# A change to a kernel

A Trainium2 kernel in Tile. Each change is traced through the code before it is run; then its result is given, and at the end why.

## The inputs

From the reference program:

~~~python
D_MODEL = 1024
BATCH = 1
SEQ = 256
DEPTH = 2
HEAD_DIM = 64
DIL_PAIRS = ((128, 1), (512, 4), (2048, 16))
N_DIL_GROUPS = len(DIL_PAIRS)
DIL_HEADS_PER_GROUP = 4
DIL_HEADS = N_DIL_GROUPS * DIL_HEADS_PER_GROUP
SB_HEADS = 4
DIL_WIDTH = DIL_HEADS * HEAD_DIM
SB_WIDTH = SB_HEADS * HEAD_DIM
DIL_OUT_WIDTH = DIL_HEADS_PER_GROUP * HEAD_DIM
N_BRANCHES = 2
IN_COLS = 3 * DIL_WIDTH + 3 * SB_WIDTH + N_BRANCHES * D_MODEL
D_FF = 2816
CONV_WIDTH = 3
ROPE_THETA = 500000.0
ROPE_DIM = HEAD_DIM // 4
Q_BLOCK = 128
NORM_EPS = 1e-5
MAX_POS_OFFSET = 4096
MASK_VALUE = -1e30
DEPTH_2 = 1
D_MIX = D_MODEL
GDN_WIDTH = D_MIX // 2
GDN_HEAD_DIM = 128
GDN_HEADS = GDN_WIDTH // GDN_HEAD_DIM
GDN_CHUNK = 64
LRU_WIDTH = D_MIX - GDN_WIDTH
LRU_BLOCKS = 8
LRU_BLOCK_DIM = LRU_WIDTH // LRU_BLOCKS
LRU_C = 8.0
CONV_WIDTH_2 = 4
D_FF_2 = 4 * D_MODEL
EPS = 1e-6
SPLIT_SIZES = (3 * GDN_WIDTH, GDN_WIDTH, GDN_HEADS, GDN_HEADS, LRU_WIDTH, LRU_WIDTH)
IN_COLS_2 = sum(SPLIT_SIZES)
def setup_inputs(seed=0):
    out = dict(first_inputs(seed))
    for name, value in second_inputs(seed + 1).items():
        if name != "x":
            out[name + "_2"] = value
    return out
def setup_inputs(seed=0):
    import zlib
    import numpy as np
    out = dict(_drawn_inputs(seed))
    spreads = {}
    factors = {'conv_b': 3.338,
     'norm_mix_w_2': 3.584,
     'gdn_norm_w_2': 18.183,
     'lru_conv_b_2': 10.263,
     'lru_gate_a_b_2': 200.0,
     'lru_gate_x_b_2': 64.0,
     'norm_mlp_w_2': 11.406,
     'final_norm_w_2': 21.888}
    for name, (base, spread) in spreads.items():
        noise = np.random.default_rng([zlib.crc32(name.encode()), seed]).standard_normal(out[name].shape)
        drawn = base * np.exp(spread * noise) if base else spread * noise
        out[name] = __import__('jax').numpy.asarray(drawn.astype(out[name].dtype))
    for name, factor in factors.items():
        out[name] = (out[name] * factor).astype(out[name].dtype)
    return out
~~~

## The kernel

This version passes the check below. Parts that the changes do not touch are left out, as marked.

~~~python
import math
from contextlib import ExitStack
import numpy as np
import concourse.bass as bass
import concourse.tile as tile
from concourse import mybir
F32 = mybir.dt.float32
F32R = mybir.dt.float32r
BF = mybir.dt.bfloat16
I32 = mybir.dt.int32
AF = mybir.ActivationFunctionType
OP = mybir.AluOpType
PSUM = bass.MemoryType.PSUM
P = 128
T = 256
KB = 8
L = 2
NFF = 22
NUP = 11
# ... lines 20 to 33 left out
VOFF, NV = _vec_layout()
# ... lines 35 to 39 left out
BUFS = {"a": 2, "ps": 4, "g": 4}
COFF = {"ident": 0, "ones": 128, "perm": 256, "gt": 384}
NCST = 512
def kernel_body(tc, I, O, tap=lambda *a: None, upto=99):
    nc = tc.nc
    V, S, PE, G = nc.vector, nc.scalar, nc.tensor, nc.gpsimd
    ctx = ExitStack()
    with ctx:
        cst = ctx.enter_context(tc.tile_pool(name="cst", bufs=1))
        rawp = ctx.enter_context(tc.tile_pool(name="raw", bufs=3))
        hip = ctx.enter_context(tc.tile_pool(name="hi", bufs=7))
        lop = ctx.enter_context(tc.tile_pool(name="lo", bufs=7))
# ... lines 52 to 68 stand in the diff
        gtm = cf[:, 384:512]
        def vc(name, j=0, n=1):
            o = VOFF[name][0] + j
            return vec[:, o:o + n]
# ... lines 73 to 81 stand in the diff
                lo = lop.tile([P, 1024], F32R, name="wl")
                S.activation(h, raw[:, j:j + 1024], AF.Copy)
# ... lines 84 to 104 stand in the diff
            for kb in range(KB):
                wh, wl = w(kb)
                for t in range(2):
                    c = slice(128 * t, 128 * t + 128)
                    o = ps[t]
                    PE.matmul(o, xh[:, kb, c], wh, start=kb == 0, stop=False, skip_group_check=True)
                    PE.matmul(o, xl[:, kb, c], wh, start=False, stop=False, skip_group_check=True)
                    PE.matmul(o, xh[:, kb, c], wl, start=False, stop=kb == KB - 1, skip_group_check=True)
            return ps
        class Norm:
            def __init__(self, tag="acc"):
                self.acc = nrm.tile([P, 2, T], F32, name="acc", tag=tag, bufs=1)
# ... lines 117 to 129 left out
        def rsqrt_cols(v, n):
            yi = nrm.tile([P, n], I32, name="yi", tag="yi", bufs=2)
            y = nrm.tile([P, n], F32, name="y", tag="y", bufs=4)
            t = nrm.tile([P, n], F32, name="t", tag="yt", bufs=2)
            V.tensor_scalar(yi, v.bitcast(I32), 1, None, op0=OP.arith_shift_right)
            V.tensor_scalar(yi, yi, -1.0, float(0x5f3759df), op0=OP.mult, op1=OP.add)
            cur = yi.bitcast(F32)
            for _ in range(3):
                V.scalar_tensor_tensor(t, cur, 1.0, cur, op0=OP.mult, op1=OP.mult)
                V.scalar_tensor_tensor(t, t, -0.5, v, op0=OP.mult, op1=OP.mult)
# ... lines 140 to 168 stand in the diff
        def split(h, lo, src):
            S.activation(h, src, AF.Copy)
            V.tensor_tensor(lo, src, h.bitcast(F32), op=OP.subtract)
# ... lines 172 to 188 stand in the diff
            V.tensor_scalar(a, a, vc("inv_freq"), None, op0=OP.mult)
            V.tensor_scalar(k, a, 1.0 / (2 * math.pi), 12582912.0, op0=OP.mult, op1=OP.add)
            V.tensor_scalar(k, k, -12582912.0, None, op0=OP.add)
# ... lines 192 to 194 left out
            for c in (c1, c2, c3):
# ... lines 196 to 206 stand in the diff
        x = [x]
        def gate_chunk(l, c, Gt, xh, xl, rb2):
            ps = mm_feat(chunk_w(I["w_in"][l, 6 + c]), xh, xl)
            for j in range(2):
                V.tensor_tensor(Gt[:, j], ps[j], rb2, op=OP.mult)
        def layer1(l, xh, xl, nm):
            with tc.tile_pool(name="gt", bufs=1) as gt:
# ... lines 214 to 216 left out
                yB = gt.tile([P, 2, T], F32R, name="yBh")
# ... lines 218 to 224 stand in the diff
                    skT = at.tile([P, 2, 2, T], F32, name="skT")
                    vt = at.tile([P, 2, 1024], F32, name="vt")
                    G.memset(kT[0:64, :, 1], 0.0)
                    G.memset(kT[64:128, :, 0], 0.0)
                    G.memset(skT[0:64, :, 1], 0.0)
# ... lines 230 to 243 stand in the diff
                            S.activation(q0, ps[j], AF.Copy)
                            pp = aps.tile([P, 2, T], F32, name="pp", tag="a", bufs=2)
                            PE.matmul(pp, perm, q0, start=True, stop=True)
# ... lines 247 to 250 left out
                            if mb < 6:
                                V.tensor_tensor(qT[:, mb:mb + 2], t1, t2, op=OP.add)
                            else:
# ... lines 254 to 275 stand in the diff
                                     bufs=2 if t == 0 else 1)
                        for h in range(4):
                            PE.matmul(z[:, h], sqT[:, h // 2, 128 * t:128 * t + 128],
# ... lines 279 to 308 stand in the diff
                        for h2 in range(2):
                            h = 2 * m + h2
                            r = slice(64 * h2, 64 * h2 + 64)
# ... lines 312 to 320 left out
                    for h in range(4):
                        p0 = at.tile([P, 3, T], F32, name="p0", tag="p0", bufs=2)
                        p1 = at.tile([P, 3, 128], F32, name="p1", tag="p1", bufs=2)
                        for t in range(2):
# ... lines 325 to 327 left out
                            for g in range(3):
                                hd = 4 * g + h
                                PE.matmul(s_[:, g], qT[:, hd // 2, 128 * t:128 * t + 128],
                                          kT[:, hd // 2, hd % 2, 0:n],
                                          start=True, stop=True,
                                          skip_group_check=True)
                            sm = at.tile([P, 3, n], F32, name="sm", tag="t4", bufs=4)
                            st = at.tile([P, 4], F32, name="st", tag="st", bufs=4)
# ... lines 336 to 342 stand in the diff
                            for s in range(t + 1):
                                pT = aps.tile([P, 3, 128], F32, name="pT", tag="a", bufs=2)
# ... lines 345 to 369 left out
                    tap(f"yB{l}", yB)
                with tc.tile_pool(name="mx", bufs=1, reuse_waits="tile") as mx, \
                        tc.tile_pool(name="mps", bufs=2, space=PSUM, reuse_waits="tile") as mps:
# ... lines 373 to 382 stand in the diff
                    ml = mx.tile([P, KB, T], F32R, name="ml")
                    for m in range(KB):
# ... lines 385 to 396 left out
                    for c in range(2):
                        w = chunk_w(I["w_out"][l, c])
                        ps = mm_feat(w, mh, ml)
                        residual(ps, 4 * c, nm, nxh, nxl, "norm_ffn", l * 8)
            tap(f"xm{l}", x[0])
# ... lines 402 to 411 stand in the diff
                        for kb in range(2):
# ... lines 413 to 421 stand in the diff
                    y = ff.tile([P, 2, T], F32, name="cy")
                    for j in range(2):
                        f = l * 66 + (2 * c + j) * 3
                        S.activation(y[:, j], au[:, j, 2:], AF.Identity, scale=vc("conv_w", f + 2),
                                     bias=vc("conv_b", l * 22 + 2 * c + j))
# ... lines 427 to 443 stand in the diff
                    for j in range(4):
                        residual_pair(acc[j], 2 * j, nm, xh, xl, "norm_mix", (l + 1) * 8)
# ... lines 446 to 457 left out
        def residual(ps, m, nm, nxh, nxl, gain, o):
            for j in range(2):
                residual_pair(ps[j], m + 2 * j, nm, nxh, nxl, gain, o)
# ... lines 461 to 468 left out
        V.tensor_tensor(g12, vc("norm_final", 0, 8), vc("norm_mix_w_2", 0, 8), op=OP.mult)
# ... lines 470 to 475 left out
        def conv4(src, name, i, bias, out):
            o = 4 * i
            S.activation(out, src[:, 3:], AF.Identity, scale=vc(name, o + 3), bias=bias)
            for k in range(3):
                V.scalar_tensor_tensor(out, src[:, k:k + T], vc(name, o + k), out, op0=OP.mult, op1=OP.add)
        def rsqrt_wide(pool, ps, scale, eps, tags=("rv", "ry", "rt")):
            v = pool.tile([P, 512], F32, name="rv", tag=tags[0])
# ... lines 483 to 490 stand in the diff
            return y
        with tc.tile_pool(name="pp", bufs=1) as pp, \
                tc.tile_pool(name="gps", bufs=4, space=PSUM, reuse_waits="tile") as gps:
            def bank(shape):
                return gps.tile(shape, F32, name="g", tag="g", bufs=4)
# ... lines 496 to 501 left out
            wbh = pp.tile([P, 64], F32R, name="wbh")
            wbl = pp.tile([P, 64], F32R, name="wbl")
            split(wbh, wbl, wba)
# ... lines 505 to 524 stand in the diff
            mh = pp.tile([P, KB, T], F32R, name="mh")
            ml = pp.tile([P, KB, T], F32R, name="ml")
            zs = pp.tile([P, 4, T], F32, name="zs")
            sc = pp.tile([P, 64], F32, name="sc")
            beta = sc[:, 0:8].rearrange("p (b h) -> p b h", b=2)
            gneg = sc[:, 8:16].rearrange("p (b h) -> p b h", b=2)
            sp8 = sc[:, 16:20]
# ... lines 532 to 546 stand in the diff
                        V.tensor_tensor(pad[:, :, 3:], ps[j], rb2, op=OP.mult)
# ... lines 548 to 556 stand in the diff
                s12 = sc[:, 24:36]
                V.tensor_tensor(s12[:, 0:8].rearrange("p (b h) -> p b h", b=2), pt[:, :, 4:8],
                                vc("dt_bias", 0, 4)[:, None, :].to_broadcast([P, 2, 4]), op=OP.add)
# ... lines 560 to 568 stand in the diff
                V.tensor_tensor(lw, lw, u, op=OP.subtract)
                V.scalar_tensor_tensor(lw, s12, 0.0, lw, op0=OP.max, op1=OP.add)
# ... lines 571 to 580 stand in the diff
                for i in range(4):
# ... lines 582 to 593 left out
                Em = g1.tile([P, 4, 384], F32, name="Em")
                for h in range(4):
                    d = bank([P, 384])
                    for b in range(2):
                        lg = g1.tile([P, P], F32, name="lg", tag="lg", bufs=4)
                        V.tensor_scalar(lg, gtm, gneg[:, b, h:h + 1], None, op0=OP.mult)
                        if b == 0:
                            PE.matmul(d[:, 0:256], lg, incl, start=True, stop=False, skip_group_check=True)
                            PE.matmul(d[:, 128:256], gneg[:, 1, h:h + 1].to_broadcast([P, P]),
                                      incl[:, 0:128], start=False, stop=True, skip_group_check=True)
# ... lines 604 to 610 stand in the diff
                tap("Em", Em)
# ... lines 612 to 627 left out
            with tc.tile_pool(name="g2", bufs=1, reuse_waits="tile") as g2:
# ... lines 629 to 641 left out
                for n in range(1, 7):
                    for b in range(2):
                        dg = NP_[:, :, 256 * b:256 * b + 128]
                        py = bank([P, 4, P])
                        for h in range(4):
                            PE.matmul(py[:, h], dg[:, h], W[b][:, h], start=True, stop=True,
                                      skip_group_check=True)
                        Y = g2.tile([P, 4, P], F32, name="Y", tag="Y" + "ab"[b])
# ... lines 650 to 664 stand in the diff
                for b in range(2):
                    pu = bank([P, 4, P])
# ... lines 667 to 670 left out
                    if b == 0:
# ... lines 672 to 678 left out
                        V.tensor_tensor(R, VV[:, 1], px, op=OP.subtract)
                    V.tensor_tensor(ut, pu, beta[:, b, :, None].to_broadcast([P, 4, P]), op=OP.mult)
# ... lines 681 to 686 stand in the diff
                    V.memset(pad[:, :, 0:3], 0.0)
                    V.tensor_tensor(pad[:, :, 3:], ps[j], rb2, op=OP.mult)
# ... lines 689 to 693 left out
                for j, bn in enumerate(("lru_gate_a_b_2", "lru_gate_x_b_2")):
                    g_ = g2.tile([P, 4, T], F32, name=f"lg{j}")
                    for i in range(2):
                        pg = bank([P, 2, T])
                        for k in range(2):
# ... lines 699 to 705 stand in the diff
                gel = g2.tile([P, 4, T], F32, name="gel")
                for j in range(2):
                    V.tensor_tensor(gel[:, 2 * j:2 * j + 2], ps[j], rb2, op=OP.mult)
                ps = mm_feat(chunk_w(I["w_in_2"][5]), xh, xl)
# ... lines 710 to 730 stand in the diff
                        h = 2 * j + i
                        PE.matmul(po[:, i], U[0][:, h], AT[:, h, 0:256], start=True, stop=False,
# ... lines 733 to 740 left out
                    PE.matmul(ps, ones, sq, start=True, stop=True)
                    y = rsqrt_wide(g2, ps, 1.0 / 128, 1e-6, ("Ya", "ry", "Yb"))
# ... lines 743 to 773 stand in the diff
                    t_ = ff.tile([P, 2, T], F32, name="t_")
# ... lines 775 to 790 stand in the diff
                nc.sync.dma_start(O["out"][:, m], y)
# ... lines 792 to 828 left out
    vec = np.zeros((P, NV), f)
# ... lines 830 to 856 left out
    cf = np.zeros((P, NCST), f)
# ... lines 858 to 893 left out
    I = {k: nc.dram_tensor(f"in_{k}", v.shape, mybir.dt.from_np(v.dtype), kind="ExternalInput").ap()
         for k, v in arrays.items()}
# ... lines 896 to 901 left out
~~~

## The check

Each version is built for the chip and then run in the instruction-level simulator with its race detector on. The run must end, and the outputs must be finite and agree with the reference within bounds. A version can fail by a data race, a semaphore race, a deadlock, NaN or inf, wrong values, a read of memory that it has not written, or a refusal by the build. The simulator fills memory that was never written with NaN and refuses most reads of bytes that still belong to an earlier tile. Tile gives a tile its slot at its first write; tiles of one tag take their slots in the order in which the code first writes them, while other ready work may be reordered; a deadlock over slots is found when the kernel is built.

## Change 1, to the kernel above

~~~diff
--- before.py
+++ after.py
@@ -52,17 +52,16 @@
         xp = ctx.enter_context(tc.tile_pool(name="xp", bufs=1))
         nrm = ctx.enter_context(tc.tile_pool(name="nrm", bufs=1))
         mm = ctx.enter_context(tc.tile_pool(name="mm", bufs=4, space=PSUM))
+        D = nc.sync
         vec = cst.tile([P, NV], F32, name="vec")
-        S.dma_start(vec, I["vec"])
         x = xp.tile([P, KB, T], F32, name="x")
-        for j in range(2):
-            S.dma_start(x[:, 4 * j:4 * j + 4], I["xT"][:, 4 * j:4 * j + 4])
         cf = cst.tile([P, NCST], F32, name="cf")
-        S.dma_start(cf, I["cf"])
         b1 = ctx.enter_context(ExitStack())
         cst1 = b1.enter_context(tc.tile_pool(name="cst1", bufs=1))
         msk = cst1.tile([P, NM], BF, name="msk")
-        S.dma_start(msk, I["msk"])
+        pos_i = cst1.tile([P, T], I32, name="pos_i")
+        S.dma_start(vec[:, 0:8], I["vec"][:, 0:8])
+        D.dma_start(x[:, 0:2], I["xT"][:, 0:2])
         ident = cf[:, 0:128]
         ones = cf[:, 128:256]
         perm = cf[:, 256:384]
@@ -73,9 +72,26 @@
         def mk(name):
             o, w = MOFF[name]
             return msk[:, o:o + w]
-        def unit(ap):
+        NOSYNC = mybir.DependencyInfo(mybir.DependencyClass.NoSync, mybir.DependencyReason.DATA)
+        cur = {"load": None, "ops": []}
+        def act_set(name):
+            p = S.preload_act_table_set(name)
+            for i in cur["ops"]:
+                tc.add_manual_dep(p.ins, i.ins.name, NOSYNC, reason="tables")
+            cur["load"], cur["ops"] = p, []
+        def act(*a, **k):
+            i = S.activation(*a, **k)
+            tc.add_manual_dep(i.ins, cur["load"].ins.name, NOSYNC, reason="tables")
+            cur["ops"].append(i)
+            return i
+        act_set("silu_and_others")
+        def unit(ap, pieces=1):
             raw = rawp.tile([P, 2048], F32, name="raw")
-            nc.sync.dma_start(raw, ap)
+            n = 2048 // pieces
+            for j in range(0, 2048, n):
+                D.dma_start(raw[:, j:j + n], ap[:, j:j + n])
+                if pieces > 1:
+                    first.pop(0)()
             out = []
             for j in range(0, 2048, 1024):
                 h = hip.tile([P, 1024], F32R, name="wh")
@@ -84,21 +100,29 @@
                 V.tensor_tensor(lo, raw[:, j:j + 1024], h.bitcast(F32), op=OP.subtract)
                 out.append((h, lo))
             return out
-        def chunk_w(ap):
-            us = unit(ap[:, 0:2048]) + unit(ap[:, 2048:4096])
+        def cols512(us):
             return lambda kb: tuple(u[:, 512 * (kb % 2):512 * (kb % 2) + 512] for u in us[kb // 2])
+        def chunk_w(ap, pieces=1):
+            return cols512(unit(ap[:, 0:2048], pieces) + unit(ap[:, 2048:4096], pieces))
         def three(out, wh, wl, xh, xl, start, stop):
             PE.matmul(out, wh, xh, start=start, stop=False, skip_group_check=True)
             PE.matmul(out, wh, xl, start=False, stop=False, skip_group_check=True)
             PE.matmul(out, wl, xh, start=False, stop=stop, skip_group_check=True)
-        def mm_feat(w, xh, xl):
-            ps = [mm.tile([P, 2, T], F32, name="ps", tag="ps", bufs=4) for _ in range(2)]
-            for kb in range(KB):
+        def banks2():
+            return [mm.tile([P, 2, T], F32, name="ps", tag="ps", bufs=4) for _ in range(2)]
+        def mm_part(ps, w, xh, xl, kbs, first_kb, last_kb):
+            for kb in kbs:
                 wh, wl = w(kb)
                 for m in range(4):
                     c = slice(128 * m, 128 * m + 128)
                     three(ps[m // 2][:, m % 2], wh[:, c], wl[:, c], xh[:, kb], xl[:, kb],
-                          kb == 0 and m % 2 == 0, kb == KB - 1)
+                          kb == first_kb and m % 2 == 0, kb == last_kb)
+        def mm_feat(w, xh, xl, mid=None):
+            ps = banks2()
+            mm_part(ps, w, xh, xl, range(0, 4), 0, 7)
+            if mid is not None:
+                mid()
+            mm_part(ps, w, xh, xl, range(4, 8), 0, 7)
             return ps
         def mm_tok(w, xh, xl):
             ps = [mm.tile([P, 512], F32, name="ps", tag="ps", bufs=4) for _ in range(2)]
@@ -140,29 +164,27 @@
                 V.scalar_tensor_tensor(y, t, 1.5, cur, op0=OP.add, op1=OP.mult)
                 cur = y
             return y
-        def bcast_cols(cols, pool, tag):
-            b = pool.tile([P, 512], F32, name="bc", tag=tag, bufs=BUFS[tag])
+        def mean_cols(nm, eps, bank):
+            a = nm.acc[:, 0]
+            V.tensor_tensor(a, a, nm.acc[:, 1], op=OP.add)
+            ps = bank()
             for h in range(2):
-                PE.matmul(b[:, 128 * h:128 * h + 128], cols[:, h:h + 1].to_broadcast([P, P]), ident,
-                          start=h == 0, stop=True, skip_group_check=True)
-            return b[:, 0:T]
-        def mean_cols(acc, eps, pool, tag):
-            ps = pool.tile([P, 512], F32, name="mc", tag=tag, bufs=BUFS[tag])
-            for h in range(2):
-                for j in range(2):
-                    PE.matmul(ps[:, 128 * h:128 * h + 128], acc[:, j, 128 * h:128 * h + 128], ones,
-                              start=h == 0 and j == 0, stop=j == 1, skip_group_check=True)
+                PE.matmul(ps[:, 128 * h:128 * h + 128], a[:, 128 * h:128 * h + 128], ones,
+                          start=True, stop=True, skip_group_check=True)
             v = nrm.tile([P, 2], F32, name="v", tag="v", bufs=2)
             V.tensor_scalar(v, ps.rearrange("p (h c) -> p h c", h=4)[:, 0:2, 0], 1.0 / 1024, eps,
                             op0=OP.mult, op1=OP.add)
             return v
-        def rstd(acc, eps, pool, tag):
-            v = mean_cols(acc, eps, pool, tag)
-            col = rsqrt_cols(v, 2)
-            b = bcast_cols(col, pool, tag)
+        def rstd_cols(nm, eps, bank):
+            return rsqrt_cols(mean_cols(nm, eps, bank), 2)
+        def rows(cols, bank):
+            b = bank()
+            for h in range(2):
+                PE.matmul(b[:, 128 * h:128 * h + 128], cols[:, h:h + 1].to_broadcast([P, P]), ident,
+                          start=True, stop=True, skip_group_check=True)
             rb = nrm.tile([P, T], F32, name="rb", tag="rb", bufs=2)
-            V.tensor_copy(rb, b)
-            return col, rb
+            V.tensor_copy(rb, b[:, 0:T])
+            return rb
         def split_scaled(h, lo, src, gain):
             S.activation(h, src, AF.Copy, scale=gain)
             V.scalar_tensor_tensor(lo, src, gain, h.bitcast(F32), op0=OP.mult, op1=OP.subtract)
@@ -172,17 +194,29 @@
         def new_x():
             return (xp.tile([P, KB, T], F32R, name="xh", tag="xh"),
                     xp.tile([P, KB, T], F32R, name="xl", tag="xl"))
+        wz = cst.tile([P, 512], BF, name="wz")
+        V.memset(wz, 0.0)
+        wps = mm.tile([P, 512], F32, name="wps", tag="ps", bufs=4)
+        for _ in range(9):
+            PE.matmul(wps, wz[:, 0:128], wz, start=True, stop=True)
         xh, xl = new_x()
+        for m in range(KB):
+            split_scaled(xh[:, m], xl[:, m], x[:, m], vc("norm_mix", m))
         nm = Norm()
+        first = [lambda j=j: D.dma_start(x[:, 2 * j:2 * j + 2], I["xT"][:, 2 * j:2 * j + 2])
+                 for j in range(1, 4)]
+        def rest():
+            D.dma_start(cf, I["cf"])
+            D.dma_start(vec[:, 8:], I["vec"][:, 8:])
+            D.dma_start(pos_i, I["pos"].to_broadcast([P, T]))
+            D.dma_start(msk, I["msk"])
+        first.append(rest)
+        w_first = chunk_w(I["w_in"][0, 3], 2)
         for j in range(4):
-            for m in (2 * j, 2 * j + 1):
-                split_scaled(xh[:, m], xl[:, m], x[:, m], vc("norm_mix", m))
             nm.add(x[:, 2 * j:2 * j + 2])
         cosT = cst1.tile([P, T], F32, name="cosT")
         sinT = cst1.tile([P, T], F32, name="sinT")
         with tc.tile_pool(name="rt", bufs=1) as rt:
-            pos_i = rt.tile([P, T], I32, name="pos_i")
-            S.dma_start(pos_i, I["pos"].to_broadcast([P, T]))
             a = rt.tile([P, T], F32, name="a")
             k = rt.tile([P, T], F32, name="k")
             V.tensor_copy(a, pos_i)
@@ -196,11 +230,11 @@
                 V.scalar_tensor_tensor(a, k, -c, a, op0=OP.mult, op1=OP.add)
             lim = 3.1415925
             V.tensor_scalar(a, a, lim, -lim, op0=OP.min, op1=OP.max)
-            S.activation(sinT, a, AF.Sin)
+            act(sinT, a, AF.Sin)
             V.tensor_scalar(k, a, -1.0, None, op0=OP.mult)
             V.tensor_tensor(k, k, a, op=OP.max)
             V.tensor_scalar(k, k, -1.0, math.pi / 2, op0=OP.mult, op1=OP.add)
-            S.activation(cosT, k, AF.Sin)
+            act(cosT, k, AF.Sin)
             V.tensor_scalar(sinT, sinT, vc("sgn"), None, op0=OP.mult)
             V.tensor_scalar(cosT, cosT, -1.0, None, op0=OP.add)
             V.tensor_scalar(cosT, cosT, vc("rope"), 1.0, op0=OP.mult, op1=OP.add)
@@ -218,7 +252,7 @@
                 yBl = gt.tile([P, 2, T], F32R, name="yBl")
                 with tc.tile_pool(name="at", bufs=1, reuse_waits="tile") as at, \
                         tc.tile_pool(name="aps", bufs=1, space=PSUM, reuse_waits="tile") as aps:
-                    col, rb = rstd(nm.acc, 1e-5, aps, "a")
+                    ab = lambda: aps.tile([P, 512], F32, name="ab", tag="a", bufs=2)
                     qT = at.tile([P, 6, T], F32, name="qT")
                     kT = at.tile([P, 6, 2, T], F32, name="kT")
                     sqT = at.tile([P, 2, T], F32, name="sqT")
@@ -230,14 +264,9 @@
                     G.memset(skT[64:128, :, 0], 0.0)
                     cosR = at.tile([P, T], F32, name="cosR")
                     sinR = at.tile([P, T], F32, name="sinR")
-                    V.tensor_tensor(cosR, cosT, rb, op=OP.mult)
-                    V.tensor_tensor(sinR, sinT, rb, op=OP.mult)
                     cb = cosR[:, None, :].to_broadcast([P, 2, T])
                     sb = sinR[:, None, :].to_broadcast([P, 2, T])
-                    rb2 = rb[:, None, :].to_broadcast([P, 2, T])
-                    for c in range(3):
-                        w = chunk_w(I["w_in"][l, c])
-                        ps = mm_feat(w, xh, xl)
+                    def rope(c, ps):
                         for j in range(2):
                             mb = 4 * c + 2 * j
                             q0 = at.tile([P, 2, T], F32, name="q0", tag="t4", bufs=4)
@@ -254,22 +283,24 @@
                                 for h in range(2):
                                     r = slice(64 * h, 64 * h + 64)
                                     V.tensor_tensor(kT[r, mb - 6:mb - 4, h], t1[r], t2[r], op=OP.add)
-                    w = chunk_w(I["w_in"][l, 3])
-                    ps = mm_feat(w, xh, xl)
-                    V.scalar_tensor_tensor(sqT, ps[0], 0.125, rb2, op0=OP.mult, op1=OP.mult)
-                    for h in range(2):
-                        r = slice(64 * h, 64 * h + 64)
-                        V.tensor_tensor(skT[r, :, h], ps[1][r], rb2[r], op=OP.mult)
-                    for c in range(2):
-                        w = chunk_w(I["w_in"][l, 4 + c])
-                        ps = mm_tok(w, xh, xl)
+                    def vals(c, ps):
                         for t in range(2):
                             S.activation(vt[:, t, 512 * c:512 * c + 512], ps[t], AF.Copy,
                                          scale=col[:, t:t + 1])
-                    tap(f"qT{l}", qT)
-                    tap(f"kT{l}", kT)
-                    tap(f"vt{l}", vt)
-                    pt = {}
+                    ps3 = mm_feat(w_first if l == 0 else chunk_w(I["w_in"][l, 3]), xh, xl)
+                    col = rstd_cols(nm, 1e-5, ab)
+                    box = []
+                    ps0 = mm_feat(chunk_w(I["w_in"][l, 0]), xh, xl, lambda: box.append(rows(col, ab)))
+                    rb = box[0]
+                    rb2 = rb[:, None, :].to_broadcast([P, 2, T])
+                    V.scalar_tensor_tensor(sqT, ps3[0], 0.125, rb2, op0=OP.mult, op1=OP.mult)
+                    for h in range(2):
+                        r = slice(64 * h, 64 * h + 64)
+                        V.tensor_tensor(skT[r, :, h], ps3[1][r], rb2[r], op=OP.mult)
+                    V.tensor_tensor(cosR, cosT, rb, op=OP.mult)
+                    V.tensor_tensor(sinR, sinT, rb, op=OP.mult)
+                    act_set("natural_log_exp_and_others")
+                    zs = []
                     for t in range(2):
                         n = 128 * (t + 1)
                         z = aps.tile([P, 4, n], F32, name="z", tag="a" if t == 0 else "b",
@@ -279,30 +310,42 @@
                                       skT[:, h // 2, h % 2, 0:n], start=True,
                                       stop=True, skip_group_check=True)
                         neg = mk(f"sn{t}")[:, None, :].to_broadcast([P, 4, n])
-                        zm = at.tile([P, 4, n], F32, name="zm", tag="t4", bufs=4)
+                        zm = at.tile([P, 4, n], F32, name=f"zm{t}")
                         V.tensor_tensor(zm, z, neg, op=OP.add)
                         e = at.tile([P, 4, n], F32, name="e", tag="t4", bufs=4)
                         S.activation(e, zm, AF.Abs)
-                        S.activation(e, e, AF.Exp, scale=-1.0)
-                        S.activation(e, e, AF.Ln, bias=1.0)
+                        act(e, e, AF.Exp, scale=-1.0)
+                        act(e, e, AF.Ln, bias=1.0)
                         V.scalar_tensor_tensor(e, zm, 0.0, e, op0=OP.max, op1=OP.add)
                         cs = at.tile([P, 4, n], F32, name="cs", tag="t4", bufs=4)
                         for h in range(4):
                             er = e[:, h, ::-1]
                             V.tensor_tensor_scan(cs[:, h, ::-1], er, er, 0.0, op0=OP.add, op1=OP.max)
                         V.tensor_tensor(zm, zm, cs, op=OP.subtract)
-                        S.activation(zm, zm, AF.Exp)
-                        tap(f"sb{l}{t}", zm)
+                        act(zm, zm, AF.Exp)
+                        zs.append(zm)
+                    ps1 = mm_feat(chunk_w(I["w_in"][l, 1]), xh, xl)
+                    rope(0, ps0)
+                    ps2 = mm_feat(chunk_w(I["w_in"][l, 2]), xh, xl)
+                    rope(1, ps1)
+                    ps4 = mm_tok(chunk_w(I["w_in"][l, 4]), xh, xl)
+                    rope(2, ps2)
+                    ps5 = mm_tok(chunk_w(I["w_in"][l, 5]), xh, xl)
+                    vals(0, ps4)
+                    vals(1, ps5)
+                    tap(f"qT{l}", qT)
+                    tap(f"kT{l}", kT)
+                    tap(f"vt{l}", vt)
+                    pt = [at.tile([P, 4, T], F32, name="st0", tag="p0", bufs=2),
+                          at.tile([P, 4, 128], F32, name="st1", tag="p1", bufs=2)]
+                    for t in range(2):
                         for s in range(t + 1):
                             pT = aps.tile([P, 4, 128], F32, name="pT", tag="a", bufs=2)
                             for h in range(4):
-                                PE.transpose(pT[:, h], zm[:, h, 128 * s:128 * s + 128], ident)
-                            if t == 0:
-                                pt[0] = at.tile([P, 4, T], F32, name="st0", tag="p0", bufs=2)
+                                PE.transpose(pT[:, h], zs[t][:, h, 128 * s:128 * s + 128], ident)
                             if s == 0:
                                 S.activation(pt[0][:, :, 128 * t:128 * t + 128], pT, AF.Copy)
                             else:
-                                pt[1] = at.tile([P, 4, 128], F32, name="st1", tag="p1", bufs=2)
                                 S.activation(pt[1], pT, AF.Copy)
                     for m in range(2):
                         o = aps.tile([P, T], F32, name="o", tag="a", bufs=2)
@@ -336,7 +379,7 @@
                             V.tensor_tensor_reduce(sm, s_, mk(f"d{t}").rearrange("p (g s) -> p g s", g=3),
                                                    1.0, -3e38, OP.add, OP.max, st[:, 0:1])
                             V.tensor_scalar(st[:, 1:2], st[:, 0:1], -0.125, None, op0=OP.mult)
-                            S.activation(sm, sm, AF.Exp, bias=st[:, 1:2], scale=0.125,
+                            act(sm, sm, AF.Exp, bias=st[:, 1:2], scale=0.125,
                                          accum_out=st[:, 2:3])
                             V.reciprocal(st[:, 3:4], st[:, 2:3])
                             V.tensor_scalar(sm, sm, st[:, 3:4], None, op0=OP.mult)
@@ -373,10 +416,11 @@
                     for c in range(2, 4):
                         Gt.append(mx.tile([P, 2, 2, T], F32, name=f"G{c}"))
                         gate_chunk(l, c, Gt[c], xh, xl, rb2)
+                    act_set("sigmoid_and_others")
                     for m in range(KB):
                         for b in range(2):
                             g = Gt[m // 2][:, m % 2, b]
-                            S.activation(g, g, AF.Sigmoid, bias=vc("b_gate", l * 16 + 8 * b + m))
+                            act(g, g, AF.Sigmoid, bias=vc("b_gate", l * 16 + 8 * b + m))
                     wa = unit(I["w_proj"][l, :, 0:2048])
                     wb = unit(I["w_proj"][l, :, 2048:4096])
                     mh = mx.tile([P, KB, T], F32R, name="mh")
@@ -402,10 +446,8 @@
             xh, xl = nxh, nxl
             with tc.tile_pool(name="ff", bufs=2) as ff, \
                     tc.tile_pool(name="fps", bufs=1, space=PSUM, reuse_waits="tile") as fps:
-                col, rb = rstd(nm.acc, 1e-5, mm, "ps")
-                rb2 = rb[:, None, :].to_broadcast([P, 2, T])
-                acc = [fps.tile([P, 2, T], F32, name=f"acc{j}") for j in range(4)]
-                pend = None
+                act_set("silu_and_others")
+                accb = lambda: fps.tile([P, 512], F32, name="nb", tag="acc3")
                 def down(c, gh, gl, wd):
                     last = c == NUP - 1
                     for m in range(KB):
@@ -413,9 +455,18 @@
                             cc = slice(128 * m, 128 * m + 128)
                             three(acc[m // 2][:, m % 2], wd[kb][0][:, cc], wd[kb][1][:, cc], gh[:, kb], gl[:, kb],
                                   c == 0 and kb == 0 and m % 2 == 0, last and kb == 1)
+                box = []
+                ps_next = mm_feat(chunk_w(I["w_up"][l, 0]), xh, xl)
+                col = rstd_cols(nm, 1e-5, accb)
                 for c in range(NUP):
-                    w = chunk_w(I["w_up"][l, c])
-                    ps = mm_feat(w, xh, xl)
+                    ps = ps_next
+                    if c + 1 < NUP:
+                        ps_next = mm_feat(chunk_w(I["w_up"][l, c + 1]), xh, xl,
+                                          (lambda: box.append(rows(col, accb))) if c == 0 else None)
+                    if c == 0:
+                        rb = box[0]
+                        rb2 = rb[:, None, :].to_broadcast([P, 2, T])
+                        acc = [fps.tile([P, 2, T], F32, name=f"acc{j}", tag=f"acc{j}") for j in range(4)]
                     au = ff.tile([P, 2, T + 2], F32, name="au")
                     V.memset(au[:, :, 0:2], 0.0)
                     V.tensor_tensor(au[:, :, 2:], ps[0], rb2, op=OP.mult)
@@ -427,17 +478,14 @@
                         for k in range(2):
                             V.scalar_tensor_tensor(y[:, j], au[:, j, k:k + T], vc("conv_w", f + k), y[:, j],
                                                    op0=OP.mult, op1=OP.add)
-                    S.activation(y, y, AF.Silu)
+                    act(y, y, AF.Silu)
                     b = ff.tile([P, 2, T], F32, name="bu")
                     V.tensor_tensor(b, ps[1], rb2, op=OP.mult)
                     V.tensor_tensor(b, b, y, op=OP.mult)
                     gh = ff.tile([P, 2, T], F32R, name="gh")
                     gl = ff.tile([P, 2, T], F32R, name="gl")
                     split(gh, gl, b)
-                    if pend is not None:
-                        down(*pend)
-                    pend = (c, gh, gl, unit(I["w_down"][l, c]))
-                down(*pend)
+                    down(c, gh, gl, unit(I["w_down"][l, c]))
                 nm = Norm()
                 xh, xl = new_x()
                 if l + 1 < L:
@@ -483,8 +531,8 @@
             y = pool.tile([P, 512], F32, name="ry", tag=tags[1])
             t = pool.tile([P, 512], F32, name="rt", tag=tags[2])
             V.tensor_scalar(v, ps, scale, eps, op0=OP.mult, op1=OP.add)
-            S.activation(y, v, AF.Ln)
-            S.activation(y, y, AF.Exp, scale=-0.5)
+            act(y, v, AF.Ln)
+            act(y, y, AF.Exp, scale=-0.5)
             S.activation(t, y, AF.Square)
             V.scalar_tensor_tensor(t, t, -0.5, v, op0=OP.mult, op1=OP.mult)
             V.scalar_tensor_tensor(y, t, 1.5, y, op0=OP.add, op1=OP.mult)
@@ -505,20 +553,7 @@
             incl = pp.tile([P, T], F32, name="incl")
             V.tensor_copy(incl, m2[:, 0:256])
             lvl = [m2[:, 256 + 128 * n:384 + 128 * n][:, None, :].to_broadcast([P, 4, P]) for n in range(7)]
-            v1 = mean_cols(nm[0].acc, 1e-5, gps, "g")
-            r1 = rsqrt_cols(v1, 2)
-            v2 = mean_cols(nm[1].acc, 0.0, gps, "g")
-            V.tensor_tensor(v2, v2, r1, op=OP.mult)
-            V.tensor_tensor(v2, v2, r1, op=OP.mult)
-            V.tensor_scalar(v2, v2, 1e-6, None, op0=OP.add)
-            r2 = rsqrt_cols(v2, 2)
-            r12 = nrm.tile([P, 2], F32, name="r12")
-            V.tensor_tensor(r12, r1, r2, op=OP.mult)
-            rb = nrm.tile([P, T], F32, name="rb", tag="rb", bufs=2)
-            V.tensor_copy(rb, bcast_cols(r12, gps, "g"))
-            rb2 = rb[:, None, :].to_broadcast([P, 2, T])
-            r1b = nrm.tile([P, T], F32, name="rb", tag="rb", bufs=2)
-            V.tensor_copy(r1b, bcast_cols(r1, gps, "g"))
+            gb = lambda: bank([P, 512])
             NP_ = pp.tile([P, 4, 384], F32, name="NP")
             AT = pp.tile([P, 4, 384], F32, name="AT")
             VV = pp.tile([P, 2, 4, P], F32, name="VV")
@@ -532,15 +567,31 @@
             sp4 = sc[:, 20:24]
             with tc.tile_pool(name="g1", bufs=1, reuse_waits="tile") as g1:
                 qk = []
+                ps_next = mm_feat(chunk_w(I["w_in_2"][0]), xh, xl)
+                pb = bank([8, T])
+                for kb in range(KB):
+                    three(pb, wbh[:, 8 * kb:8 * kb + 8], wbl[:, 8 * kb:8 * kb + 8], xh[:, kb],
+                          xl[:, kb], kb == 0, kb == KB - 1)
+                v2 = mean_cols(nm[1], 0.0, gb)
+                r1 = rsqrt_cols(mean_cols(nm[0], 1e-5, gb), 2)
+                V.tensor_tensor(v2, v2, r1, op=OP.mult)
+                V.tensor_tensor(v2, v2, r1, op=OP.mult)
+                V.tensor_scalar(v2, v2, 1e-6, None, op0=OP.add)
+                r2 = rsqrt_cols(v2, 2)
+                r12 = nrm.tile([P, 2], F32, name="r12")
+                V.tensor_tensor(r12, r1, r2, op=OP.mult)
+                box = []
                 for c in range(3):
-                    ps = mm_feat(chunk_w(I["w_in_2"][c]), xh, xl)
-                    if c == 1:
-                        pb = bank([8, T])
-                        for kb in range(KB):
-                            three(pb, wbh[:, 8 * kb:8 * kb + 8], wbl[:, 8 * kb:8 * kb + 8], xh[:, kb],
-                                  xl[:, kb], kb == 0, kb == KB - 1)
+                    ps = ps_next
+                    if c < 2:
+                        ps_next = mm_feat(chunk_w(I["w_in_2"][c + 1]), xh, xl,
+                                          (lambda: box.append(rows(r12, gb))) if c == 0 else None)
+                    if c == 0:
+                        rb = box[0]
+                        rb2 = rb[:, None, :].to_broadcast([P, 2, T])
                         ba = g1.tile([8, T], F32, name="ba")
                         V.tensor_tensor(ba, pb, rb[0:8], op=OP.mult)
+                        r1b = rows(r1, gb)
                     for j in range(2):
                         pad = g1.tile([P, 2, T + 3], F32, name="pad", tag="pad", bufs=2)
                         V.memset(pad[:, :, 0:3], 0.0)
@@ -548,9 +599,10 @@
                         q = g1.tile([P, 2, T], F32, name=f"q{c}{j}")
                         for i in range(2):
                             conv4(pad[:, i], "gdn_conv_w_2", 4 * c + 2 * j + i, 0.0, q[:, i])
-                        S.activation(q, q, AF.Silu)
+                        act(q, q, AF.Silu)
                         qk.append(q)
                 tap("qkv", qk[0])
+                act_set("natural_log_exp_and_others")
                 pt = bank([P, 2, 8])
                 for b in range(2):
                     PE.transpose(pt[:, b], ba[:, 128 * b:128 * b + 128], ident[0:8, 0:8])
@@ -560,9 +612,9 @@
                 V.tensor_scalar(s12[:, 8:12], vc("lru_a_param_2", 0, 4), -1.0, None, op0=OP.mult)
                 u, w1, lw = sc[:, 36:48], sc[:, 48:60], g1.tile([P, 12], F32, name="lw")
                 S.activation(u, s12, AF.Abs)
-                S.activation(u, u, AF.Exp, scale=-1.0)
+                act(u, u, AF.Exp, scale=-1.0)
                 V.tensor_scalar(w1, u, 1.0, None, op0=OP.add)
-                S.activation(lw, w1, AF.Ln)
+                act(lw, w1, AF.Ln)
                 V.scalar_tensor_tensor(u, w1, 1.0, u, op0=OP.subtract, op1=OP.subtract)
                 V.reciprocal(w1, w1)
                 V.tensor_tensor(u, u, w1, op=OP.mult)
@@ -571,10 +623,10 @@
                 V.tensor_scalar(sp8, lw[:, 8:12], -8.0, None, op0=OP.mult)
                 V.tensor_scalar(sp4, lw[:, 8:12], 4.0, None, op0=OP.mult)
                 ea = sc[:, 60:64]
-                S.activation(ea, vc("A_log", 0, 4), AF.Exp)
+                act(ea, vc("A_log", 0, 4), AF.Exp)
                 V.scalar_tensor_tensor(gneg, lw[:, 0:8].rearrange("p (b h) -> p b h", b=2), -1.0,
                                        ea[:, None, :].to_broadcast([P, 2, 4]), op0=OP.mult, op1=OP.mult)
-                S.activation(beta, pt[:, :, 0:4], AF.Exp, scale=-1.0)
+                act(beta, pt[:, :, 0:4], AF.Exp, scale=-1.0)
                 V.tensor_scalar(beta, beta, 1.0, None, op0=OP.add)
                 V.reciprocal(beta, beta)
                 tap("sc", sc)
@@ -604,7 +656,7 @@
                         else:
                             PE.matmul(d[:, 256:384], lg, incl[:, 0:128], start=True, stop=True,
                                       skip_group_check=True)
-                    S.activation(Em[:, h], d, AF.Exp)
+                    act(Em[:, h], d, AF.Exp)
                 for b in range(2):
                     e = Em[:, :, 256 * b:256 * b + 128]
                     V.tensor_tensor(e, e, m2[:, 0:128][:, None, :].to_broadcast([P, 4, P]), op=OP.mult)
@@ -650,15 +702,19 @@
                         V.tensor_tensor(Y, py, lvl[n], op=OP.mult)
                         pz = bank([P, 4, P])
                         if n < 6:
-                            pw = bank([P, 4, P])
                             for h in range(4):
-                                PE.matmul(pw[:, h], Tr[b][:, h], Y[:, h], start=True, stop=True,
+                                PE.matmul(pz[:, h], Tr[b][:, h], Y[:, h], start=True, stop=True,
                                           skip_group_check=True)
-                            V.tensor_tensor(W[b], W[b], pw, op=OP.subtract)
-                        for h in range(4):
-                            PE.matmul(pz[:, h], Y[:, h], Tr[b][:, h], start=True, stop=True,
-                                      skip_group_check=True)
-                        V.tensor_tensor(Tr[b], Tr[b], pz, op=OP.subtract)
+                            V.tensor_tensor(W[b], W[b], pz, op=OP.subtract)
+                            pz = bank([P, 4, P])
+                            for h in range(4):
+                                PE.transpose(pz[:, h], W[b][:, h], ident)
+                            S.activation(Tr[b], pz, AF.Copy)
+                        else:
+                            for h in range(4):
+                                PE.matmul(pz[:, h], Y[:, h], Tr[b][:, h], start=True, stop=True,
+                                          skip_group_check=True)
+                            V.tensor_tensor(Tr[b], Tr[b], pz, op=OP.subtract)
                 tap("T0", Tr[0])
                 U = []
                 R = VV[:, 0]
@@ -681,6 +737,7 @@
                     U.append(ut)
                 tap("U0", U[0])
                 ps = mm_feat(chunk_w(I["w_in_2"][3]), xh, xl)
+                act_set("sigmoid_and_others")
                 xr = g2.tile([P, 4, T], F32, name="xr")
                 for j in range(2):
                     pad = g2.tile([P, 2, T + 3], F32, name="lpad", tag="lpad", bufs=1)
@@ -699,7 +756,7 @@
                             PE.matmul(pg[:, k], bd[:, j, 2 * i + k], xr[:, 2 * i + k], start=True, stop=True,
                                       skip_group_check=True)
                         for k in range(2):
-                            S.activation(g_[:, 2 * i + k], pg[:, k], AF.Sigmoid, bias=vc(bn, 2 * i + k))
+                            act(g_[:, 2 * i + k], pg[:, k], AF.Sigmoid, bias=vc(bn, 2 * i + k))
                     gate.append(g_)
                 r_, i_ = gate
                 ps = mm_feat(chunk_w(I["w_in_2"][4]), xh, xl)
@@ -710,21 +767,33 @@
                 for j in range(2):
                     V.tensor_tensor(zs[:, 2 * j:2 * j + 2], ps[j], rb2, op=OP.mult)
                 a_ = g2.tile([P, 4, T], F32, name="la")
+                act_set("exp_and_others")
                 for m in range(4):
-                    S.activation(a_[:, m], r_[:, m], AF.Exp, scale=sp8[:, m:m + 1])
-                    S.activation(r_[:, m], r_[:, m], AF.Tanh, scale=sp4[:, m:m + 1])
+                    act(a_[:, m], r_[:, m], AF.Exp, scale=sp8[:, m:m + 1])
+                    act(r_[:, m], r_[:, m], AF.Tanh, scale=sp4[:, m:m + 1])
                 V.tensor_tensor(i_, i_, xr, op=OP.mult)
-                S.activation(r_, r_, AF.Sqrt)
+                act_set("sqrt_and_others")
+                act(r_, r_, AF.Sqrt)
                 V.scalar_tensor_tensor(r_, a_, 1.0, r_, op0=OP.add, op1=OP.mult)
                 V.tensor_tensor(r_, r_, i_, op=OP.mult)
                 for m in range(4):
                     V.tensor_tensor_scan(xr[:, m], a_[:, m], r_[:, m], 0.0, op0=OP.mult, op1=OP.add)
                 tap("lh", xr)
-                S.activation(gel, gel, AF.Gelu_apprx_tanh)
+                act_set("gelu_apprx_tanh_and_others")
+                act(gel, gel, AF.Gelu_apprx_tanh)
                 V.tensor_tensor(gel, gel, xr, op=OP.mult)
                 split(mh[:, 4:8], ml[:, 4:8], gel)
-                S.activation(zs, zs, AF.Silu)
+                act_set("silu_and_others")
+                act(zs, zs, AF.Silu)
                 V.tensor_scalar(zs, zs, vc("gdn_norm_w_2"), None, op0=OP.mult)
+                act_set("natural_log_exp_and_others")
+                for m in range(KB):
+                    V.scalar_tensor_tensor(x[0][:, m], x[0][:, m], vc("norm_final", m), r1b,
+                                           op0=OP.mult, op1=OP.mult)
+                wo = [[unit(I["w_out_2"][c, :, 2048 * k:2048 * k + 2048]) for c in range(2)] for k in (1, 0)]
+                pso = [banks2(), banks2()]
+                for c in range(2):
+                    mm_part(pso[c], cols512([None, None] + wo[0][c]), mh, ml, range(4, 8), 4, 3)
                 for j in range(2):
                     po = bank([P, 2, T])
                     for i in range(2):
@@ -743,31 +812,35 @@
                     V.tensor_tensor(o_, o_, y.rearrange("p (h t) -> p h t", h=2), op=OP.mult)
                     V.tensor_tensor(o_, o_, zs[:, 2 * j:2 * j + 2], op=OP.mult)
                     split(mh[:, 2 * j:2 * j + 2], ml[:, 2 * j:2 * j + 2], o_)
-                for m in range(KB):
-                    V.scalar_tensor_tensor(x[0][:, m], x[0][:, m], vc("norm_final", m), r1b,
-                                           op0=OP.mult, op1=OP.mult)
                 tap("mh", mh)
                 nm = Norm()
                 nxh, nxl = new_x()
                 for c in range(2):
-                    ps = mm_feat(chunk_w(I["w_out_2"][c]), mh, ml)
-                    residual(ps, 4 * c, nm, nxh, nxl, "norm_mlp_w_2", 0)
+                    mm_part(pso[c], cols512(wo[1][c]), mh, ml, range(0, 4), 4, 3)
+                    residual(pso[c], 4 * c, nm, nxh, nxl, "norm_mlp_w_2", 0)
         tap("x2", x[0])
         xh, xl = nxh, nxl
         with tc.tile_pool(name="f2", bufs=2) as ff, \
                 tc.tile_pool(name="f2ps", bufs=1, space=PSUM, reuse_waits="tile") as fps:
-            col, rb = rstd(nm.acc, 1e-6, mm, "ps")
-            rb2 = rb[:, None, :].to_broadcast([P, 2, T])
-            acc = [fps.tile([P, 2, T], F32, name=f"acc{j}") for j in range(4)]
-            pend = None
+            accb = lambda: fps.tile([P, 512], F32, name="nb", tag="acc3")
             def down2(c, gh, gl, wd):
                 for m in range(KB):
                     cc = slice(128 * m, 128 * m + 128)
                     for kb in range(4):
                         three(acc[m // 2][:, m % 2], wd[kb][0][:, cc], wd[kb][1][:, cc], gh[:, kb], gl[:, kb],
                               c == 0 and kb == 0 and m % 2 == 0, c == 7 and kb == 3)
+            box = []
+            ps_next = mm_feat(chunk_w(I["w_ff1"][0]), xh, xl)
+            col = rstd_cols(nm, 1e-6, accb)
             for c in range(8):
-                ps = mm_feat(chunk_w(I["w_ff1"][c]), xh, xl)
+                ps = ps_next
+                if c < 7:
+                    ps_next = mm_feat(chunk_w(I["w_ff1"][c + 1]), xh, xl,
+                                      (lambda: box.append(rows(col, accb))) if c == 0 else None)
+                if c == 0:
+                    rb = box[0]
+                    rb2 = rb[:, None, :].to_broadcast([P, 2, T])
+                    acc = [fps.tile([P, 2, T], F32, name=f"acc{j}", tag=f"acc{j}") for j in range(4)]
                 gh = ff.tile([P, 4, T], F32R, name="gh")
                 gl = ff.tile([P, 4, T], F32R, name="gl")
                 for j in range(2):
@@ -775,16 +848,14 @@
                     V.tensor_tensor(t_, ps[j], rb2, op=OP.mult)
                     V.scalar_tensor_tensor(t_, t_, 0.0, t_, op0=OP.max, op1=OP.mult)
                     split(gh[:, 2 * j:2 * j + 2], gl[:, 2 * j:2 * j + 2], t_)
-                if pend is not None:
-                    down2(*pend)
-                pend = (c, gh, gl, unit(I["w_ff2"][c, :, 0:2048]) + unit(I["w_ff2"][c, :, 2048:4096]))
-            down2(*pend)
+                down2(c, gh, gl, unit(I["w_ff2"][c, :, 0:2048]) + unit(I["w_ff2"][c, :, 2048:4096]))
             nm = Norm()
             for j in range(4):
                 xx = x[0][:, 2 * j:2 * j + 2]
                 V.tensor_tensor(xx, acc[j], xx, op=OP.add)
                 nm.add(xx)
-            col, rb = rstd(nm.acc, 1e-6, mm, "ps")
+            mb = lambda: mm.tile([P, 512], F32, name="ps", tag="ps", bufs=4)
+            rb = rows(rstd_cols(nm, 1e-6, mb), mb)
             for m in range(KB):
                 y = ff.tile([P, T], F32, name="yo", bufs=4)
                 V.scalar_tensor_tensor(y, x[0][:, m], vc("final_norm_w_2", m), rb, op0=OP.mult, op1=OP.mult)
~~~

### Trace

1. The diff in order.
   - Loads: `vec`, `x`, `cf`, `msk` lose their early full DMAs. Only `vec[:, 0:8]` and `x[:, 0:2]` load at once. `pos_i` moves to `cst1`.
   - `act`/`act_set`: table preloads with NoSync edges.
   - `unit(ap, pieces)`: splits the weight DMA and pops closures from `first`.
   - `mm_part`/`banks2`/`mm_feat(mid)`: tag "ps", 4 banks.
   - `mean_cols`, `rstd_cols`, `rows`: a bank callable replaces pool and tag.
   - Start: warm-up matmuls on `wz`/`wps`, the split of `x` into `xh`/`xl`, the `first` list, `w_first`.
   - Layer 1: chunk 3 comes first, then 0, 1, 2, 4, 5; `zm0`/`zm1` get their own slots; `st0`/`st1` are named earlier.
   - FFN parts: one chunk ahead, "nb" shares tag "acc3".
   - GDN part: the statistics move behind the first chunk; inversion now by transpose; `w_out_2` in two halves through `pso`.

2. Loads of `x`. The removed loop `for j in range(2): S.dma_start(x[:, 4 * j:4 * j + 4], ...)` wrote all eight blocks. The only early write is now `D.dma_start(x[:, 0:2], I["xT"][:, 0:2])`. The others are `first = [lambda j=j: D.dma_start(x[:, 2 * j:2 * j + 2], ...) for j in range(1, 4)]`, which run only when popped. Do the pops match? `chunk_w(I["w_in"][0, 3], 2)` calls `unit` twice with `pieces` 2; each has n = 1024 and j = 0, 1024, so four pops. `first` holds three x loads plus `rest`: four. The list is emptied exactly and all eight blocks do get written. The count closes.

3. When is `x` first read? In code order:
   - `xh, xl = new_x()`
   - `for m in range(KB): split_scaled(xh[:, m], xl[:, m], x[:, m], vc("norm_mix", m))`
   - `nm = Norm()`, then `first = [...]`
   - `w_first = chunk_w(I["w_in"][0, 3], 2)`

   Trip m = 0: reads `x[:, 0]`, written by the early DMA. m = 1: `x[:, 1]`, likewise. m = 2: `S.activation(h, src, AF.Copy, scale=gain)` reads `x[:, 2]`. Its writer is the j = 1 lambda, which is first called inside `unit`, after the whole split loop has been traced. Trips 3 to 7 are the same, with writers j = 1, 2, 3.

4. Could the framework still place the DMA before the read? Dependencies are taken from tile accesses as each instruction is traced. A read traced before a write gives the write a WAR edge on the read, so the DMA of `x[:, 2:4]` waits for the split of blocks 2 and 3. Reordering of ready work cannot reverse that. Could older bytes be valid? `x` is the first tile shown in pool `xp`, and the deleted DMAs were its only full loads. Its slot is taken at the write of `x[:, 0:2]`; columns 2 to 7 of that slot have no writer. The read returns unwritten bytes on every schedule. `V.scalar_tensor_tensor(lo, src, gain, ...)` reads the same blocks again. This is a certain fault.

5. Where does it go? `xh[:, 2:8]` enters `ps3 = mm_feat(w_first ...)` at kb = 2 onward, so with the NaN fill, every chunk of layer 0 would contract over NaN. The `nm.add` loop comes after `w_first` and is correctly ordered, so the statistic alone is sound. Nothing shown rewrites `xh` before `ps3`.

6. Other late loads. `vec[:, 8:]`, `cf`, `pos_i` and `msk` are written in `rest`, popped fourth. `V.tensor_copy(a, pos_i)`, `vc("inv_freq")`, `ident`, `ones` and `mk(...)` are used after `w_first`. The split uses `vc("norm_mix", 0..7)`; it is covered if that vector starts at column 0, but `_vec_layout` is left out. Everything after `w_first` closes.

7. Name clash: `cur` is a dict in the body, and `rsqrt_cols` assigns its own `cur`. That one is function-local, and the dict is only item-assigned. Closed.

8. Warm-up: `wz` is memset before nine bf16 matmuls into `wps`, all with `start=True`, never read. One "ps" bank, freed afterwards. Closed.

9. Layer 1 banks. `ps3` and `ps0` fill all four "ps" banks. `ps3` is drained by `sqT`/`skT`, which need `rb` from `mid`; that broadcast uses tag "a", not "ps". Then `ps1` takes the banks of `ps3`, `ps2` those of `ps0` after `rope(0, ps0)`, `ps4` those of `ps1`, `ps5` those of `ps2`. Every drain is coded before the next claim. No cycle.

10. `mean_cols`: `a = acc[:,0] + acc[:,1]`, then one matmul per half at columns 0 and 128. The second `start=True` clears bits over the bank, not data, as the Trainium skill's PSUM page states, and neither half accumulates further. `rows` is alike. Values keep their meaning.

11. FFN: four `acc` banks plus four "ps" banks make eight. "nb" shares the single "acc3" slot; both "nb" tiles are read (into `v` and `rb`) before `acc[3]` is first written in `down(0, ...)`. `ps` and `ps_next` use two banks each. Closed.

12. GDN: `pb` holds one "g" bank until `ba`, with two mean banks and one broadcast beside it, out of four. `r1` stays in one of four "y" slots; the second `rsqrt_cols` writes three more, which fit in the other three. Closed.

13. `wo` makes eight "wh" tiles against `bufs=7`. The eighth waits for a tile of `wo[0]`, freed by `mm_part(pso[c], ..., range(4, 8), 4, 3)`. That needs `mh[:, 4:8]`, split earlier. The eighth tile belongs to `wo[1][1]`, used only later. No cycle. Start at kb = 4 covers each bank once, and stop at kb = 3 each half of it once.

14. The inversion: `Tr` was updated by Yᵀ·Tr, the transpose of Trᵀ·Y subtracted from `W`. Copying the transpose of `W` agrees if `Tr` starts as Wᵀ; that line is left out. The table-set names, and whether `preload_act_table_set` accepts them, cannot be settled from the printed lines; the Trainium skill's ScalarE page names only some of the sets.

15. Weighing. Step 4 is certain on every schedule and is met by the first ScalarE work on block 2 of `x`, ahead of any matmul of the model. The remaining places close or rest on unseen lines. The forecast is a read of memory never written: `x[:, 2:8]` is split before its loads are issued. The same event might be reported as NaN, since that is the fill, but the root access is the unwritten read.

Verdict before the run: it reads memory that it has not written, or goes out of bounds (chance of passing: 3 in 100).

### Result

The version read memory that it had not written, or went out of bounds.

~~~text
RuntimeError: Attempt to read data for sbuf tensor x_77 (id: 7) accessed memory that's uninitialized
~~~

## Trying a fix

Steps 3 and 4 found this fault: `x_77` in the message is the tile `x`, whose columns 2 to 7 the split reads too early. The repair puts the split after the four pops, beside `nm.add`, keeping the piecewise loads; step 6 clears the other late loads.

~~~diff
--- before.py
+++ after.py
@@ -201,6 +201,4 @@
             PE.matmul(wps, wz[:, 0:128], wz, start=True, stop=True)
         xh, xl = new_x()
-        for m in range(KB):
-            split_scaled(xh[:, m], xl[:, m], x[:, m], vc("norm_mix", m))
         nm = Norm()
         first = [lambda j=j: D.dma_start(x[:, 2 * j:2 * j + 2], I["xT"][:, 2 * j:2 * j + 2])
@@ -214,4 +212,6 @@
         w_first = chunk_w(I["w_in"][0, 3], 2)
         for j in range(4):
+            for m in (2 * j, 2 * j + 1):
+                split_scaled(xh[:, m], xl[:, m], x[:, m], vc("norm_mix", m))
             nm.add(x[:, 2 * j:2 * j + 2])
         cosT = cst1.tile([P, T], F32, name="cosT")
~~~

Every block of `x` and both parts of `vec` now have their loads traced before the split reads them, so each read waits for its data. `w_first` takes four of seven "wh" slots before the split and needs nothing from it, so no slot cycle arises. The first fault may have hidden another: the table-set names, or the start of `Tr` as the transpose of `W`, which rests on left-out lines. A pass is likely. Chance of passing: 87 in 100.

The patched version passed the check.

The run confirms the order of loads and split: each block of `x` now has its DMA before its read, and the piecewise loads stay. The patch cures the fault by making each split wait for the loads of the data that it reads; it gives up placing the split of blocks 0 and 1 ahead of the first weight conversions. "step 6 clears the other late loads" is too strong: step 6 left `norm_mix` open on `_vec_layout`, which the new place makes harmless. It was not run on a chip.

## Why change 1 failed

In this kernel, a read of a tile needs a writer that is traced before it. The rule comes from Tile, which takes dependencies in the order in which the accesses are traced; the message confirms it here. Before the change, two DMAs written ahead of the split loaded all of `x`.

A chip would be harmed too: the split would take whatever bytes the slot held, and the late loads would land after it (not run).

The trace in hindsight. Step 12 is false in a detail that does not touch the fault: it has the second `rsqrt_cols` fill three more "y" slots, but that function makes its `y` tile once, before its loop, and rewrites it in each of the three trips, so each call takes one slot; the conclusion that the slots suffice holds. Steps 3 and 4 decided it, and they hold, as does step 2's count of four pops against four closures.

Step 6 rested on the left-out `_vec_layout`. The result does not settle it, since the patched version issues `vec[:, 8:]` before the split.

Step 14 rested on left-out lines for `Tr` and on the set names. The patched version keeps both unchanged and passes, so the check accepts them. Steps 9, 11, 12 and 13 found no slot cycle, and the patched version builds with those lines unchanged.

To carry over. When loads are deferred into closures popped by a later call, find the line that pops each one and check that every read that needs its data stands after that line, besides checking that the pops match the closures.
